# A change to a kernel

A Trainium2 kernel in raw Bass. Each change is traced through the code before it is run; then its result is given, and at the end why.

## The inputs

From the reference program:

~~~python
D_MODEL = 2048
BATCH = 1
SEQ = 256
DEPTH = 2
PLE_DIM = 256
POOL_EXPAND = 2
E_POOL = POOL_EXPAND * D_MODEL
POOL_WINDOWS = (2, 4, 8, 16)
N_POOL_GROUPS = len(POOL_WINDOWS)
G_POOL = E_POOL // N_POOL_GROUPS
N_HEADS = D_MODEL // 128
Q_RANK = 512
KV_RANK = 512
NOPE_DIM = 128
ROPE_DIM = 64
V_DIM = 128
QK_DIM = NOPE_DIM + ROPE_DIM
E_MLA = N_HEADS * V_DIM
ROPE_THETA = 10000.0
Q_BLOCK = 128
SM_SCALE = QK_DIM ** -0.5
NEG_INF = -1e30
EPS = 1e-6
N_POOL_LAYERS = (DEPTH + 1) // 2
N_MLA_LAYERS = DEPTH // 2
MLA_IN_DIM = Q_RANK + KV_RANK + ROPE_DIM + E_MLA
DEPTH_2 = 1
MEM_LEN = 256
HEAD_DIM = 64
A_WIDTH = 3 * D_MODEL // 8
A_HEADS = A_WIDTH // HEAD_DIM
A_PATTERNS = ((128, 1), (512, 4), (2048, 16))
B_WIDTH = D_MODEL // 4
B_HEADS = B_WIDTH // HEAD_DIM
BLOCK_Q = 128
C_HEADS = 4
C_VW = 3 * D_MODEL // 8
C_DV = C_VW // C_HEADS
C_DK = C_DV // 2
C_KW = C_HEADS * C_DK
C_GATE_RANK = 16
C_GATE_TAU = 16.0
C_CHUNK = 64
MIX_WIDTH = A_WIDTH + B_WIDTH + C_VW
def setup_inputs(seed=0):
    out = dict(first_inputs(seed))
    for name, value in second_inputs(seed + 1).items():
        if name != "x":
            out[name + "_2"] = value
    return out
def setup_inputs(seed=0):
    import zlib
    import numpy as np
    out = dict(_drawn_inputs(seed))
    spreads = {}
    factors = {'pool_scale': 2.949,
     'mla_q_norm': 4.87,
     'mla_kv_norm': 3.716,
     'ple_norm': 8.0,
     'mem_norm_2': 8.0,
     'f_bias_2': 64.0,
     'c_gate_b_2': 7.554,
     'c_norm_2': 5.779,
     'norm_cross_2': 8.0,
     'conv_b_2': 38.233,
     'norm_ffn_2': 8.0}
    for name, (base, spread) in spreads.items():
        noise = np.random.default_rng([zlib.crc32(name.encode()), seed]).standard_normal(out[name].shape)
        drawn = base * np.exp(spread * noise) if base else spread * noise
        out[name] = __import__('jax').numpy.asarray(drawn.astype(out[name].dtype))
    for name, factor in factors.items():
        out[name] = (out[name] * factor).astype(out[name].dtype)
    return out
~~~

## The kernel

This version passes the check below. Parts that the changes do not touch are left out, as marked.

~~~python
import math
from collections import namedtuple
from contextlib import ExitStack, contextmanager
import numpy as np
import concourse.bass as bass
from concourse import mybir
F32, F32R, I32 = mybir.dt.float32, mybir.dt.float32r, mybir.dt.int32
ACT = mybir.ActivationFunctionType
ALU = mybir.AluOpType
AXX = mybir.AxisListType.X
D = 2048
T = 256
KT = D // 128
NCH = D // 512
# ... lines 15 to 21 left out
A_H, B_H, C_H, C_DK, C_DV = 12, 8, 4, 96, 192
# ... lines 23 to 31 left out
D_FF = 5504
FKT = D_FF // 128
# ... lines 34 to 40 left out
RAW, RING, LEAD = 8, 4, 3
# ... lines 42 to 47 left out
GAIN_TILES = [
# ... lines 49 to 53 left out
GAIN = {name: 128 * t + sum(n for _, n in tile[:k]) for t, tile in enumerate(GAIN_TILES) for k, (name, _) in enumerate(tile)}
# ... lines 55 to 98 left out
    def at(self, name, k=0):
        v = self.n.get(name, 0) + k
        return self.reg * self.per[name] + v if self.reg is not None and self.per.get(name) else v
# ... lines 102 to 113 left out
def units_of(nkt, width=512):
# ... lines 115 to 118 left out
def build(nc, a, out):
# ... lines 120 to 122 left out
    def S(name):
        if name not in sems:
            sems[name] = ctx.enter_context(nc.semaphore(name))
        return sems[name]
    base = (nc.sbuf_base + 63) // 64 * 64
    limit = nc.sbuf_usable_end
    def at(name, off, shape, dt=F32):
        size = int(np.prod(shape[1:])) * 4
        assert base + off + size <= limit, (name, base + off + size - limit)
        return nc.alloc_sbuf_tensor_at(name, shape, dt, offset=base + off)[:]
# ... lines 133 to 144 left out
    junk = fixed("junk", [128, 512])
    sums = fixed("square_sums", [128, 16, 2, 4])
    ms = fixed("mean_square", [128, 16, 2])
    rt = fixed("root", [128, 16, 2])
    rstd = fixed("rstd", [128, 16, 2])
# ... lines 150 to 152 left out
    def arena(name, off, shape, dt=F32):
        return at(name, A0 + off, shape, dt)
    xh = arena("x_hi", 0, [128, KT, T], F32R)
    xl = arena("x_lo", 16384, [128, KT, T], F32R)
# ... lines 157 to 228 left out
    crow, ncrow = junk[0:B_H, 0:256], junk[0:B_H, 256:512]
# ... lines 230 to 233 left out
    cnb = arena("c_norm", Z0 + 4 * Z_W + 4096, [128, C_DV])
    assert 4096 + 9 * 512 <= 3 * A_W * 4 and 4096 + C_DV * 4 <= 3 * A_W * 4
    gq = arena("gla_q_T", 0, [96, C_H, T])
    gk = arena("gla_k_T", 4096, [96, C_H, T])
    ge = [arena(f"gla_decay{n}", o, [96, C_H, T]) for n, o in enumerate((8192, 26624))]
    gqs = [arena(f"gla_q_decayed{n}", o, [96, C_H, T]) for n, o in enumerate((12288, 32768))]
# ... lines 240 to 245 stand in the diff
    fy = arena("ffn_y", 32768, [128, FKT, T])
    fgs = arena("ffn_gate", 109568, [128, 2, 512])
    fvs = arena("ffn_val", 113664, [128, 2, 512])
    fcv = arena("ffn_conv", 117760, [128, 4, T])
    fyl = arena("ffn_y_lo", 32768, [128, FKT, T], F32R)
    fyh = arena("ffn_y_hi", 76800, [128, FKT, T], F32R)
    fgain = arena("final_gain", 0, [128, D])
    fout = arena("final_out", 8192, [128, 2, D])
# ... lines 254 to 278 left out
    def evacuated(eng, linear):
        for back in (2, 1):
            c = CHUNKS_END[linear] - back
            eng.wait_ge(S(f"mm_free{c % 2}"), c // 2 + 2)
# ... lines 283 to 285 left out
    def chunk_out(eng, linear, c, of=4):
        n = CHUNKS_END[linear] - of + c
        eng.wait_ge(S(f"mm_free{n % 2}"), n // 2 + 2)
# ... lines 289 to 296 left out
    vectors = {"pre0": a["pre_norm"][0], "pre1": a["pre_norm"][1], "ple0": a["ple_norm"][0], "ple1": a["ple_norm"][1],
# ... lines 298 to 312 left out
        before = None
# ... lines 314 to 329 left out
    def _(sp):
        t = Tally()
        def unit(src, kts, width):
            slot = t.n.get("unit", 0) % RAW
            sp.wait_ge(S("w_lo"), t.at("unit", 1))
            if t.reg is not None:
                sp.sem_inc(S("units_begun"), 1)
            n = len(kts) * width
            dst = raw[:, slot, 0:n].rearrange("p (k n) -> p k n", n=width)
            sp.dma_start(dst, src).then_inc(S(f"raw_full{slot}"), 16)
            t.add("unit")
        def chunk(w, nkt, col, width=512):
            for kts in units_of(nkt, width):
                unit(w[:, kts[0]:kts[-1] + 1, bass.ds(col, width)], kts, width)
        def load(dst, src, sem):
            sp.dma_start(dst, src).then_inc(S(sem), 16)
        load(ident, a["c_ident"], "ident_in")
        load_gains(sp, (0,), "rows_in0")
        for tt in range(2):
            load(h[:, tt, :], a["x"][0, tt * 128:(tt + 1) * 128, :], "h_in")
        load(band.rearrange("p w n -> p (w n)"), a["c_band"], "band_in")
        with sp.Fori(0, WB) as g, t.loop(g, WB, unit=UNITS_POOL):
            for half in range(2):
                for c in range(2):
                    chunk(w_pool, KT, g * 1024 + (half * E_POOL + c * 512))
# ... lines 355 to 358 left out
        with sp.Fori(0, 2) as g, t.loop(g, 2, unit=32):
            for c in range(2):
                chunk(w_pout, 32, g * 1024 + c * 512)
        def columns(w, col=0):
            with sp.Fori(0, 2) as g, t.loop(g, 2, unit=16):
                for c in range(2):
                    chunk(w, KT, g * 1024 + (c * 512 + col))
        def layer_end(n):
            for c in range(NCH):
# ... lines 368 to 370 left out
        for c in range(7):
            chunk(w_min, KT, c * MIN_W, MIN_W)
        for c in range(6):
            chunk(w_uq, 4, c * 512)
        with sp.Fori(0, 2) as g, t.loop(g, 2, unit=8):
# ... lines 376 to 379 left out
        for c in range(2):
            chunk(w_ckv, KT, c * 512)
        for col, width in Z_FIRST:
            chunk(w_in2, KT, col, width)
        with sp.Fori(0, 2) as g, t.loop(g, 2, unit=16):
            for c in range(2):
                chunk(w_in2, KT, g * 2 * ZW + (c + 4) * ZW, ZW)
        for col, width in Z_LAST:
            chunk(w_in2, KT, col, width)
        chunk(w_out2, KT, 0)
        def forget_rows(dst, heads, ones_row, sums, sem):
            n = heads.stop - heads.start
            load(dst[ones_row:ones_row + 1].rearrange("o h t -> o (h t)"), a["c_ones"][:, 0:n * T], sem)
            load(dst[1 - ones_row:2 - ones_row].rearrange("o h t -> o (h t)"), sums[heads, :], sem)
        sp.wait_ge(S("at_L"), AT["a"] + 8)
        forget_rows(cq2, slice(0, 8), 0, crow, "forget_q")
        sp.wait_ge(S("at_stage"), AT["b"])
        forget_rows(ck2[:, 4:8, :], slice(0, 4), 1, ncrow, "forget_k0")
        sp.wait_ge(S("at_L"), AT["b"])
        forget_rows(ck2[:, 0:4, :], slice(4, 8), 1, ncrow, "forget_k1")
        for c in range(1, NCH):
            chunk(w_out2, KT, c * 512)
        chunk(w_cq, KT, 0)
        for c in range(NCH):
            chunk(w_co, 4, c * 512)
        with sp.Fori(0, 10) as g, t.loop(g, 10, unit=16):
            chunk(w_up, KT, g * 512 + D_FF)
            chunk(w_up, KT, g * 512)
        chunk(w_up, KT, 5120 + D_FF, 384)
        chunk(w_up, KT, 5120, 384)
# ... lines 410 to 419 stand in the diff
        pe.sem_inc(S("w_used"), RING)
        def take_bank():
            b = t.n.get("bank", 0) % 4
            pe.wait_ge(S(f"t_free{b}"), t.at(f"bank{b}", 1))
            t.add("bank")
            t.add(f"bank{b}")
            return b
# ... lines 427 to 445 left out
        def chunk(xhi, xlo, nkt, width=512, ready=None):
            s = t.n.get("chunk", 0) % 2
            pe.wait_ge(S(f"mm_free{s}"), t.at(f"set{s}", 1))
            units = units_of(nkt, width)
            for kts in units:
                slot = t.n.get("unit", 0) % RING
                pe.wait_ge(S("w_lo"), t.at("unit", RAW + 1))
                for n, k in enumerate(kts):
# ... lines 454 to 457 left out
                    for tt in range(2):
                        tok = slice(tt * 128, tt * 128 + 128)
# ... lines 460 to 468 left out
        def first_chunk(src, source_ready=None, width=512, banks_ready=None):
# ... lines 470 to 474 left out
            def ready(k):
                if k % 2 == 0:
                    if k // 2 + 3 < KT // 2:
# ... lines 478 to 484 left out
            chunk(xh, xl, KT, width, ready)
        def linear(src, source_ready=None, banks_ready=None):
            first_chunk(src, source_ready, banks_ready=banks_ready)
            for _ in range(3):
                chunk(xh, xl, KT)
        def columns(xhi=xh, xlo=xl, nkt=KT, turns=2, ready=None, width=512):
# ... lines 491 to 503 left out
        xpose(h, KT)
# ... lines 505 to 539 left out
        columns(yh, yl, 32, ready=lambda k: pe.wait_ge(S("y_lo"), Y_PIECES.index(k) + 1) if k in Y_PIECES else None)
# ... lines 541 to 550 left out
        for tt in range(2):
# ... lines 552 to 572 left out
        def attention(parts, chunks):
            def step(j, head):
# ... lines 575 to 580 left out
                if head(0):
# ... lines 582 to 590 left out
                    pe.sem_inc(S("heads_begun"), 1)
# ... lines 592 to 655 left out
        for tt in range(2):
# ... lines 657 to 660 left out
        for tt in range(2):
# ... lines 662 to 670 left out
        for _, width in Z_LAST:
            chunk(xh, xl, KT, width)
        attention([DILATED, FORGETTING], "z")
        for hd in range(C_H):
# ... lines 675 to 692 left out
        for tt in range(2):
# ... lines 694 to 711 left out
        for hd in range(C_H):
# ... lines 713 to 734 left out
        def up_turn(width, next_width):
            chunk(xh, xl, KT, width)
            gate_out(width)
            chunk(xh, xl, KT, next_width)
            s = t.n["chunk"] % 2
            to_features(fvs, width, s, t.at(f"set{s}", 1))
        with pe.Fori(0, 9) as g, t.loop(g, 9, unit=16, chunk=2, set0=1, set1=1, bank=4, bank0=1, bank1=1, bank2=1, bank3=1):
            up_turn(512, 512)
        up_turn(512, 384)
        chunk(xh, xl, KT, 384)
# ... lines 745 to 752 left out
        for c in range(NCH):
            chunk(fyh, fyl, FKT, ready=None if c else y_ready)
        assert t.n["unit"] == TOTAL_UNITS and t.n["chunk"] == CHUNKS_END["down"], t.n
    @block.scalar
    def _(act):
        t = Tally()
        def hi(k):
            for _ in range(k):
                u = t.n.get("unit", 0)
                if t.reg is not None or u < TOTAL_UNITS:
                    slot = u % RAW
                    full = 16 * (u // RAW + 1)
                    act.wait_ge(S(f"raw_full{slot}"), t.reg * (t.per["unit"] * 16 // RAW) + full if t.reg is not None else full)
                    act.wait_ge(S("w_used"), t.at("unit", 1))
                    act.activation(w_hi[:, u % RING, :], raw[:, slot, :], ACT.Copy).then_inc(S("w_hi"), 1)
                t.add("unit")
        def chunk(units):
            hi(units)
            s = t.n.get("chunk", 0) % 2
            t.add("chunk")
            act.wait_ge(S("w_used"), t.at("unit", RING - LEAD))
            return s
        def skip(units):
            hi(units)
            t.add("chunk")
        def xpose_hi(dst, nkt, g0=None):
            for g in range(nkt // 2):
                act.wait_ge(S("t_full"), t.at("bank", 1))
                bank = TB(t.n["bank"] % 4)
                if g0 is None:
                    last = act.activation(dst[:, 2 * g:2 * g + 2, :].rearrange("p k n -> p (k n)"), bank, ACT.Copy)
                else:
                    for k in range(2):
                        last = act.activation(dst[:, 2 * g + k, :], bank[:, k * 256:k * 256 + 256], ACT.Copy,
                                              scale=gain[:, g0 + 2 * g + k:g0 + 2 * g + k + 1])
                last.then_inc(S("x_hi"), 1)
                t.add("bank")
        def square(src, dst, scale=1.0, width=512):
            if t.n.get("junk"):
                act.wait_ge(S("junk_written"), t.at("junk"))
            act.activation(junk[:, 0:width], src, ACT.Square, scale=scale, accum_out=dst).then_inc(S("junk_written"), 1)
            t.add("junk")
        def squares(src, slot):
            for tt in range(2):
                for c in range(NCH):
                    square(src[:, tt, c * 512:(c + 1) * 512], sums[:, slot, tt, c:c + 1])
            act.wait_ge(S("junk_written"), t.at("junk"))
            act.sem_inc(S(f"sums{slot}"), 1)
        def first_chunk(g0=None, src=None, slot=None, between=None):
            for g in range(KT // 2):
                xpose_hi(xh[:, 2 * g:2 * g + 2, :], 2, None if g0 is None else g0 + 2 * g)
                hi(1)
                if between:
                    between(g)
                if src is not None:
                    c, tt = g // 2, g % 2
                    square(src[:, tt, c * 512:(c + 1) * 512], sums[:, slot, tt, c:c + 1])
            if src is not None:
                act.wait_ge(S("junk_written"), t.at("junk"))
                act.sem_inc(S(f"sums{slot}"), 1)
# ... lines 813 to 815 left out
            act.wait_ge(S("w_used"), t.at("unit", RING - LEAD))
            if src is not None:
                act.wait_ge(S(f"rstd{slot}"), 1)
            return s
        def root(slot):
            act.wait_ge(S(f"mean_square{slot}"), 1)
            act.activation(rt[:, slot, :], ms[:, slot, :], ACT.Sqrt).then_inc(S(f"root{slot}"), 1)
        def read_out(s, dst, func=ACT.Copy, scale=None, width=512):
# ... lines 824 to 830 stand in the diff
            last = act.activation(dst, TB(b)[src], ACT.Copy)
            if more:
                last = act.activation(more[0], TB(b)[src], ACT.Copy, scale=more[1])
            last.then_inc(S(f"t_free{b}"), 1)
            t.add("bank")
        def gain_columns(tiles):
            b = t.n.get("bank", 0) % 4
            act.wait_ge(S("t_full"), t.at("bank", 1))
            for n in tiles:
                r = sum(x for _, x in GAIN_TILES[n])
                last = act.activation(gain[:, n * 128:n * 128 + r], TB(b)[:, n * 128:n * 128 + r], ACT.Copy)
            last.then_inc(S(f"t_free{b}"), 1)
# ... lines 843 to 849 stand in the diff
        act.wait_ge(S("rope_reduced"), 2)
        act.activation(rc_sin, ang, ACT.Sin)
        act.activation(rc_cos, red, ACT.Sin).then_inc(S("rope_tables"), 1)
        act.wait_ge(S("rstd0"), 1)
        with act.Fori(0, WB) as g, t.loop(g, WB, unit=UNITS_POOL, chunk=6, bank=8):
            for c in range(2):
                read_out(chunk(8), lambda tt: ut[:, tt, c * 512:c * 512 + 512], scale=0)
            for c in range(2):
                read_out(chunk(8), lambda tt: sg[:, tt, c * 512:c * 512 + 512], ACT.Silu, scale=0)
                if c == 0:
                    xpose_hi(plh, 8)
            for c in range(2):
                skip(4)
            for c in range(2):
                for k2 in range(2):
                    b = t.n["bank"] % 4
                    act.wait_ge(S("t_full"), t.at("bank", 1))
                    for k in range(2):
                        f = c * 4 + 2 * k2 + k
                        last = act.activation(y32[:, bass.ds(g * 8 + f, 1), :].rearrange("p o n -> p (o n)"),
                                              TB(b)[:, k * 256:k * 256 + 256], ACT.Copy,
                                              scale=gain[:, bass.ds(g * 8 + (GAIN["pool_scale"] + f), 1)])
# ... lines 872 to 875 left out
        for n in range(6):
            k = slice(Y_PIECES[n], Y_PIECES[n + 1])
            act.activation(yh[:, k, :], y32[:, k, :], ACT.Copy).then_inc(S("y_hi"), 1)
        def mixer_chunk(s, slot, c):
            for tt in range(2):
                square(MM(s, tt), sums[:, slot, tt, c:c + 1])
            read_out(s, lambda tt: outt[:, tt, c * 512:(c + 1) * 512])
        def layer_end(n, slot):
            root(slot)
            for c in range(NCH):
                read_out(chunk(1), lambda tt: proj[:, tt, c * 512:(c + 1) * 512])
            for c in range(NCH):
                s = first_chunk(GAIN[f"ple{n}"], h, slot + 1) if c == 0 else chunk(8)
                act.wait_ge(S("gated"), 4 * n + c + 1)
                read_out(s, lambda tt: sig[:, c % 2, tt, :], ACT.Sigmoid, scale=slot + 1)
        xpose_hi(ph, 2)
        for c in range(NCH):
            mixer_chunk(chunk(16), 1, c)
        layer_end(0, 1)
        s = first_chunk(GAIN["pre1"], h, 3)
        def latent(s, tt, c0, c1, col, slot, part):
            square(MM(s, tt)[:, c0:c1], sums[:, slot, tt, part:part + 1], rstd[:, 3, tt:tt + 1], c1 - c0)
            return act.activation(lat[:, tt, col:col + c1 - c0], MM(s, tt)[:, c0:c1], ACT.Copy, scale=rstd[:, 3, tt:tt + 1])
        for tt in range(2):
# ... lines 900 to 903 left out
        for tt in range(2):
# ... lines 905 to 909 left out
        for tt in range(2):
            latent(s, tt, 0, more, 2 * MIN_W, 5, 1)
            act.activation(kpe[:, tt, :], MM(s, tt)[:, more:more + ROPE], ACT.Copy, scale=rstd[:, 3, tt:tt + 1])
            last = act.activation(gm[:, tt, 0:MIN_W - more - ROPE], MM(s, tt)[:, more + ROPE:MIN_W], ACT.Silu, scale=rstd[:, 3, tt:tt + 1])
        last.then_inc(S(f"mm_free{s}"), 1)
        for c in range(4):
# ... lines 916 to 918 left out
            if c == 2:
                hi(2)
                from_bank(kpt, (slice(0, 64), slice(0, 256)))
                xpose_hi(qlh, 4, GAIN["q_norm"])
# ... lines 923 to 926 left out
        for c in range(6):
            read_out(chunk(2), lambda tt: qt[:, tt, c * 512:(c + 1) * 512], scale=4)
            if c == 0:
                xpose_hi(klh, 4, GAIN["kv_norm"])
# ... lines 931 to 933 left out
        def attention(parts):
            def step(j, head):
                if head(3):
                    s, (at, hd) = slot(j, 3), head(3)
                    act.wait_ge(S("at_PT"), t.at("at", j - 2))
                    act.activation(PTS[s].rearrange("p k n -> p (k n)")[:, 0:at.keys0 + 256], TB(s)[:, 0:at.keys0 + 256], ACT.Copy)\
                       .then_inc(S("at_PTE"), 1)
                if head(0):
                    s, (at, hd) = slot(j, 0), head(0)
                    act.wait_ge(S("at_T"), t.at("at", 1 + j))
                    if at is MLA:
                        act.activation(QP[s], ps[0:ROPE, s, 0:256], ACT.Copy)
                    act.activation(QK[s][0:at.d], TB(s)[0:at.d, :].rearrange("p (m n) -> p m n", m=2), ACT.Copy).then_inc(S("at_TE"), 1)
# ... lines 947 to 956 left out
        xpose_hi(ph, 2)
        for c in range(NCH):
            mixer_chunk(chunk(8) if c else first_chunk(), 6, c)
        layer_end(1, 6)
        for c in range(2):
            read_out(chunk(8) if c else first_chunk(GAIN["mem"], memt, 8), lambda tt: kvm[:, tt, c * 512:(c + 1) * 512], scale=8)
        from_bank(relrow, (slice(0, A_H), slice(0, 384)))
# ... lines 964 to 967 left out
        z_out(first_chunk(GAIN["mix"], h, 9), *Z_FIRST[0])
        act.wait_ge(S("rel_out"), 16)
        for hd in range(A_H):
# ... lines 971 to 973 left out
        for n in range(A_H // 2):
            from_bank(relb[:, 2 * n:2 * n + 2, :].rearrange("p h n -> p (h n)"), (slice(0, 128), slice(0, 512)))
            if n % 2:
                hi(1)
        z_out(chunk(5), *Z_FIRST[2])
        act.wait_ge(S("ones_set"), 2)
        from_bank(glt[0:16, :], (slice(0, 16), slice(0, 256)))
        z_out(chunk(8), *Z_FIRST[3])
        t.add("bank", 2)
        hi(3)
# ... lines 984 to 988 left out
        from_bank(crow, (slice(0, B_H), slice(0, 256)), ncrow, -1.0)
# ... lines 990 to 993 left out
        for col, width in Z_LAST:
# ... lines 995 to 997 left out
        for hd in range(C_H):
            act.wait_ge(S("t_full"), t.at("bank", 1))
            b = t.n["bank"] % 4
            act.activation(gq[:, hd, :], TB(b)[0:C_DK, 0:256], ACT.Copy, scale=C_DK ** -0.5)
            act.activation(gk[:, hd, :], TB(b)[0:C_DK, 256:512], ACT.Copy).then_inc(S(f"t_free{b}"), 1)
# ... lines 1003 to 1009 left out
               .then_inc(S("gla_e"), 1)
        for tt in range(2):
            last = act.activation(mix[:, tt, A_W + B_W:D], z[:, tt, Z_RC:Z_RC + C_VW], ACT.Silu)
        last.then_inc(S("rc_silu"), 1)
        t.add("bank", 2 + 1 + 2 * 7)
        def gla_norm(g):
# ... lines 1016 to 1025 stand in the diff
        act.wait_ge(S("gla_o"), 1)
        first_chunk(between=gla_norm)
        for c in range(1, NCH):
            skip(8)
        products(act, "out2")
        read_out(first_chunk(GAIN["cross"], h, 10), lambda tt: cqt[:, tt, :], scale=10)
        attention([CROSS])
        heads_done(act, "end")
        xpose_hi(xh, 4)
        for c in range(NCH):
            skip(2)
        products(act, "co")
        read_out(first_chunk(GAIN["ffn"], h, 11), lambda tt: fgs[:, tt, :], scale=11)
        def silu_conv(width):
            act.wait_ge(S("conv_done"), t.at("conv", 1))
# ... lines 1041 to 1069 stand in the diff
        t = Tally()
        dve.sem_inc(S("w_lo"), RAW)
        for name in ("mm_free0", "mm_free1", "t_free0", "t_free1", "t_free2", "t_free3"):
            dve.sem_inc(S(name), 1)
        dve.sem_inc(S("gated"), 2)
        dve.sem_inc(S("at_done"), 4)
        dve.sem_inc(S("at_PTE"), 4)
        def link(ins):
            ins.then_inc(S("dve_chain"), 1)
            t.add("chain")
            dve.wait_ge(S("dve_chain"), t.at("chain"))
        def lo(k):
            for _ in range(k):
                u = t.n.get("unit", 0)
                if t.reg is not None or u < TOTAL_UNITS:
                    dve.wait_ge(S("w_hi"), t.at("unit", 1))
                    dve.tensor_tensor(w_lo[:, u % RING, :], raw[:, u % RAW, :], w_hi[:, u % RING, :].bitcast(F32), ALU.subtract)\
                       .then_inc(S("w_lo"), 1)
                t.add("unit")
        def chunk(units):
            lo(units)
            s = t.n.get("chunk", 0) % 2
            t.add("chunk")
            dve.wait_ge(S("w_used"), t.at("unit", RING - LEAD))
            return s
        def skip(units):
            lo(units)
            t.add("chunk")
        def xpose_lo(dst, hi_part, nkt, g0=None):
            for g in range(nkt // 2):
                dve.wait_ge(S("x_hi"), t.at("xh", 1))
                b = t.n["bank"] % 4
                if g0 is None:
                    k = slice(2 * g, 2 * g + 2)
                    last = dve.tensor_tensor(dst[:, k, :].rearrange("p k n -> p (k n)"), TB(b),
                                             hi_part[:, k, :].rearrange("p k n -> p (k n)").bitcast(F32), ALU.subtract)
                else:
                    for k in range(2):
                        c = g0 + 2 * g + k
                        last = dve.scalar_tensor_tensor(dst[:, 2 * g + k, :], TB(b)[:, k * 256:k * 256 + 256], gain[:, c:c + 1],
                                                        hi_part[:, 2 * g + k, :].bitcast(F32), ALU.mult, ALU.subtract)
                last.then_inc(S(f"t_free{b}"), 1)
                t.add("bank")
                t.add("xh")
        def first_chunk(g0=None, slot=None, between=None):
            for g in range(KT // 2):
                k = slice(2 * g, 2 * g + 2)
                xpose_lo(xl[:, k, :], xh[:, k, :], 2, None if g0 is None else g0 + 2 * g)
                lo(1)
# ... lines 1119 to 1125 left out
        def mean(slot, width, cols=NCH):
            link(dve.reduce_sum(ms[:, slot, :], sums[:, slot, :, 0:cols], AXX))
            dve.tensor_scalar(ms[:, slot, :], ms[:, slot, :], 1.0 / width, EPS, ALU.mult, ALU.add).then_inc(S(f"mean_square{slot}"), 1)
        def inverse(slot):
            dve.wait_ge(S(f"root{slot}"), 1)
            dve.reciprocal(rstd[:, slot, :], rt[:, slot, :]).then_inc(S(f"rstd{slot}"), 1)
            dve.wait_ge(S(f"rstd{slot}"), 1)
        def norm(slot, width=D):
            dve.wait_ge(S(f"sums{slot}"), 1)
# ... lines 1135 to 1137 left out
        link(dve.tensor_copy(posf, posi))
        for tt in range(2):
            last = dve.tensor_scalar(ang[:, tt, :], freqs, posf[:, tt:tt + 1], None, ALU.mult)
        link(last)
        ROUND = 1.5 * 2.0 ** 23
        PI = float(np.float32(3.1415925))
        link(dve.tensor_scalar(turns_, ang, 1.0 / (2 * math.pi), None, ALU.mult))
        link(dve.tensor_scalar(turns_, turns_, ROUND, ROUND, ALU.add, ALU.subtract))
        link(dve.scalar_tensor_tensor(ang, turns_, -6.28125, ang, ALU.mult, ALU.add))
        link(dve.scalar_tensor_tensor(ang, turns_, -(2 * math.pi - 6.28125), ang, ALU.mult, ALU.add))
        link(dve.tensor_scalar(red, ang, math.pi / 2, math.pi, ALU.add, ALU.is_gt))
        link(dve.tensor_scalar(red, red, -2 * math.pi, math.pi / 2, ALU.mult, ALU.add))
# ... lines 1150 to 1159 stand in the diff
            for c in range(3):
                skip(8)
            xpose_lo(pll, plh, 8)
            skip(8)
            for c in range(2):
                s = chunk(4)
                if c == 0:
                    for k in range(2):
                        dve.wait_ge(S(f"mm_free{k}"), t.reg * 3 + (t.n["chunk"] - 1) // 2 + 1)
                for tt in range(2):
                    last = dve.tensor_tensor(mxs[:, c, tt, :], MM(s, tt), sg[:, tt, c * 512:(c + 1) * 512], ALU.mult)
                last.then_inc(S(f"mm_free{s}"), 1)
            t.add("bank", 4)
        for n in range(6):
            k = slice(Y_PIECES[n], Y_PIECES[n + 1])
            dve.wait_ge(S("y_hi"), n + 1)
            dve.tensor_tensor(yl[:, k, :], y32[:, k, :], yh[:, k, :].bitcast(F32), ALU.subtract).then_inc(S("y_lo"), 1)
        def columns(turns=2, units=8):
            with dve.Fori(0, turns) as g, t.loop(g, turns, unit=2 * units, chunk=2):
                for c in range(2):
                    skip(units)
        def layer_end(n, slot, mixer):
            evacuated(dve, mixer)
            mean(slot, D)
            inverse(slot)
            def update(c):
                cols = slice(c * 512, c * 512 + 512)
                dve.wait_ge(S("post_gained"), 4 * n + c + 1)
                for tt in range(2):
                    last = dve.scalar_tensor_tensor(h[:, tt, cols], outt[:, tt, cols], rstd[:, slot, tt:tt + 1], h[:, tt, cols],
                                                    ALU.mult, ALU.add)
                last.then_inc(S(f"h_post{n}"), 1)
            update(0)
            skip(1)
            update(1)
            for c in range(3):
                skip(1)
            first_chunk(GAIN[f"ple{n}"], slot + 1, lambda g: update(g + 2) if g < 2 else None)
            evacuated(dve, f"proj{n}")
            for c in range(NCH):
                if c:
                    lo(8)
                    t.add("chunk")
                dve.wait_ge(S("w_used"), t.at("unit", RING - LEAD))
                k = t.n["chunk"] - 1
                dve.wait_ge(S(f"mm_free{k % 2}"), k // 2 + 2)
                if c < NCH - 1:
                    gate_times_proj(c)
                    add_gated(c)
        def gate_times_proj(c):
            for tt in range(2):
                last = dve.tensor_tensor(sig[:, c % 2, tt, :], sig[:, c % 2, tt, :], proj[:, tt, c * 512:(c + 1) * 512], ALU.mult)
            link(last)
# ... lines 1213 to 1217 left out
        def last_gated(g):
            if g == 0:
                gate_times_proj(NCH - 1)
            if g == 1:
                add_gated(NCH - 1)
        def rope(x1, x2, cos, sin, tmp):
            link_all = [dve.tensor_tensor(tmp[0], x1, cos, ALU.mult), dve.tensor_tensor(tmp[1], x2, sin, ALU.mult),
                        dve.tensor_tensor(tmp[2], x2, cos, ALU.mult), dve.tensor_tensor(tmp[3], x1, sin, ALU.mult)]
            link(link_all[-1])
            dve.tensor_tensor(x1, tmp[0], tmp[1], ALU.subtract)
            return dve.tensor_tensor(x2, tmp[2], tmp[3], ALU.add)
        def early_latents():
            chunk_out(dve, "mla_in", 1, of=7)
            chunk_out(dve, "mla_in", 2, of=7)
# ... lines 1232 to 1238 left out
        xpose_lo(pl, ph, 2)
        columns(units=16)
        layer_end(0, 1, "pool_out")
        first_chunk(GAIN["pre1"], 3, last_gated)
        for c in range(1, 7):
            skip(8)
# ... lines 1245 to 1257 left out
        for tt in range(2):
# ... lines 1259 to 1265 left out
        def attention(parts):
            def step(j, head):
# ... lines 1268 to 1280 left out
                if head(1):
# ... lines 1282 to 1284 left out
                    for q, (c0, nk) in enumerate(((0, at.keys0), (at.keys0, 256))):
                        src, dst = ps[:, s, c0:c0 + nk], LG_[s][:, c0:c0 + nk]
                        if at is CROSS:
                            last = dve.tensor_scalar(dst, src, scale, None, ALU.mult)
                        else:
                            mask = relb[:, bass.ds(hd, 1), :].rearrange("p o n -> p (o n)") if at is DILATED else causal
                            last = dve.scalar_tensor_tensor(dst, src, scale, mask[:, 256 - nk:256], ALU.mult, ALU.add)
                    link(last)
                    for q, (c0, nk) in enumerate(((0, at.keys0), (at.keys0, 256))):
                        last = dve.reduce_max(nmx[:, s, q:q + 1], LG_[s][:, c0:c0 + nk], AXX, negate=True)
# ... lines 1295 to 1298 left out
        xpose_lo(pl, ph, 2)
        first_chunk()
        for c in range(1, NCH):
            skip(8)
        layer_end(1, 6, "mla_out")
        first_chunk(GAIN["mem"], 8, last_gated)
        skip(8)
        t.add("bank")
        first_chunk(GAIN["mix"], 9)
        skip(8)
        t.add("bank", A_H // 2)
        skip(8)
        t.add("bank")
        skip(8)
        gate_columns_out(dve)
        link(dve.tensor_tensor(la[:, :, C_KW:C_KW + B_H], z[:, :, Z_FL:Z_FL + B_H], fbias.unsqueeze(1).broadcast_to([128, 2, B_H]), ALU.add))
        for tt in range(2):
# ... lines 1316 to 1320 left out
        link(dve.tensor_scalar(lm, la, 0.0, None, ALU.min))
        dve.scalar_tensor_tensor(la, la, 0.0, lm, ALU.max, ALU.subtract).then_inc(S("gate_abs"), 1)
        lo(3)
        dve.wait_ge(S("gate_exp"), 2)
        link(dve.tensor_tensor(lgd, lm, la, ALU.subtract))
        dve.tensor_scalar(lf8, lgd[:, :, C_KW:C_KW + B_H], 8.0, None, ALU.mult).then_inc(S("log_forget"), 1)
        skip(5)
        t.add("bank")
        skip(8)
        columns(2)
        for _ in Z_LAST:
            skip(8)
        evacuated(dve, "z")
# ... lines 1334 to 1336 left out
        t.add("bank", C_H)
        dve.wait_ge(S("gla_in"), 48)
        def attn_part(tt, lv, first=False):
            dve.wait_ge(S("t_full"), t.at("bank", 1))
            b = t.n["bank"] % 4
            src = TB(b).rearrange("p (h n) -> p h n", h=C_H)
            if first:
                ins = dve.tensor_tensor(gat[:, tt], src, gmask[:, 0, :].unsqueeze(1).broadcast_to([128, C_H, 128]), ALU.mult)
            elif lv == 0:
                ins = dve.tensor_copy(gat[:, 2], src)
            else:
                ins = dve.copy_predicated(gat[:, tt], gmask[:, lv, :].bitcast(I32).unsqueeze(1).broadcast_to([128, C_H, 128]), src)
            ins.then_inc(S(f"t_free{b}"), 1)
            t.add("bank")
        for tt in range(2):
            attn_part(tt, 0, True)
        banks_read(dve, t)
        def decayed(lv):
            dve.wait_ge(S("gla_e"), lv + 1)
            dve.tensor_tensor(gqs[lv % 2], gq, ge[lv % 2], ALU.mult)
            dve.tensor_tensor(gks[lv % 2], gk, ge[lv % 2], ALU.mult).then_inc(S("gla_s"), 1)
# ... lines 1358 to 1362 left out
            for tt in range(2 if lv else 1):
                attn_part(tt, lv)
        dve.wait_ge(S("gla_o"), 1)
        for tt in range(2):
            last = dve.tensor_copy(oc[:, tt], ps[:, 0:4, tt * C_DV:(tt + 1) * C_DV])
        link(last)
        dve.sem_inc(S("gla_out_read"), 1)
# ... lines 1370 to 1376 stand in the diff
                link(dve.reciprocal(cst[:, 2, :], cst[:, 1, :]))
                link(dve.tensor_tensor(oc8, oc8, cst[:, 2, :].unsqueeze(2).broadcast_to([128, 8, C_DV]), ALU.mult))
            if g == 2:
                dve.wait_ge(S("rc_gate"), 1)
                mc = mix[:, :, A_W + B_W:D]
                dve.tensor_tensor(mc, mc, oc.rearrange("p t h n -> p t (h n)"), ALU.mult).then_inc(S("mix_ready"), 1)
        def add_chunk(s, col):
# ... lines 1384 to 1388 left out
        dve.wait_ge(S("w_used"), t.at("unit", RING - LEAD))
        add_chunk(s, 0)
        for c in range(1, NCH):
            add_chunk(chunk(8), c * 512)
        first_chunk(GAIN["cross"], 10)
        attention([CROSS])
        xpose_lo(xl, xh, 4)
        for c in range(NCH):
            add_chunk(chunk(2), c * 512)
        first_chunk(GAIN["ffn"], 11)
        def up_turn(width, tile, then, units=8):
            nt = width // 128
            s = chunk(units)
            for tt in range(2):
                last = dve.tensor_scalar(fvs[:, tt, 0:width], MM(s, tt)[:, 0:width], rstd[:, 11, tt:tt + 1], None, ALU.mult)
            last.then_inc(S(f"mm_free{s}"), 1)
            lo(min(then, 1))
            b0 = t.n["bank"] % 4
            bank = lambda k: TB((b0 + k // 2) % 4)[:, (k % 2) * 256:(k % 2) * 256 + 256]
            col = lambda name, k: gain[:, bass.ds(tile + (GAIN[name] + k), 1)]
            dve.wait_ge(S("t_full"), t.at("bank", 2))
            for k in range(nt):
                last = dve.tensor_scalar(fcv[:, k, :], bank(k), col("conv_w2", k), col("conv_b", k), ALU.mult, ALU.add)
            link(last)
            lo(min(then, 1))
            for k in range(nt):
                last = dve.scalar_tensor_tensor(fcv[:, k, 1:T], bank(k)[:, 0:T - 1], col("conv_w1", k), fcv[:, k, 1:T], ALU.mult, ALU.add)
            link(last)
            lo(min(then, 1))
            for k in range(nt):
                last = dve.scalar_tensor_tensor(fcv[:, k, 2:T], bank(k)[:, 0:T - 2], col("conv_w0", k), fcv[:, k, 2:T], ALU.mult, ALU.add)
                if k == 1:
                    last.then_inc(S(f"t_free{b0}"), 1)
            link(last)
            dve.sem_inc(S(f"t_free{(b0 + 1) % 4}"), 1)
            dve.sem_inc(S("conv_done"), 1)
            t.add("bank", 2)
            t.add("conv")
            if then > 3:
                skip(then - 3)
            dve.wait_ge(S("t_full"), t.at("bank", 2))
            dve.wait_ge(S("conv_silu"), t.at("conv"))
            for k2 in range(2):
                n = min(2, nt - 2 * k2)
                b = t.n["bank"] % 4
                ins = dve.tensor_tensor(fy[:, bass.ds(tile + 2 * k2, n), :], fcv[:, 2 * k2:2 * k2 + n, :],
                                        TB(b)[:, 0:n * 256].rearrange("p (k n) -> p k n", n=256), ALU.mult)
                ins.then_inc(S("y_pairs") if k2 else S(f"t_free{b}"), 1)
                t.add("bank")
            dve.wait_ge(S("y_pairs"), t.at("pair", 1))
            dve.sem_inc(S(f"t_free{b}"), 1)
# ... lines 1440 to 1463 stand in the diff
        Q = {"mla": lambda hd: qt[:, :, bass.ds(hd * 192, 192)], "a": lambda hd: z[:, :, bass.ds(hd * 64 + Z_QA, 64)],
             "b": lambda hd: z[:, :, bass.ds(hd * 64 + Z_QB, 64)]}
        K = {"mla": lambda hd: kv[:, :, bass.ds(hd * 256, 128)], "a": lambda hd: z[:, :, bass.ds(hd * 64 + Z_KA, 64)],
             "b": lambda hd: z[:, :, bass.ds(hd * 64 + Z_KB, 64)]}
        def stage(part, first=None):
            def rows_of(s, hd):
                pool.tensor_copy(QP[s][0:2, :], cq2[:, bass.ds(hd, 1), :].rearrange("p o n -> p (o n)")).then_inc(S("rows_staged"), 1)
# ... lines 1471 to 1486 left out
        def load(dst, src, sem):
            pool.dma_start(dst, src).then_inc(S(sem), 16)
        def layer_end(n):
            products(pool, "pool" if n == 0 else "ukv", 8)
            load(pgain, a["post_norm"][n:n + 1, :].broadcast_to([128, D]), f"post_gain_in{n}")
            pool.wait_ge(S(f"post_gain_in{n}"), 16)
            for c in range(NCH):
                chunk_out(pool, ("pool_out", "mla_out")[n], c)
                cols = slice(c * 512, c * 512 + 512)
                for tt in range(2):
                    last = pool.tensor_tensor(outt[:, tt, cols], outt[:, tt, cols], pgain[:, cols], ALU.mult)
                last.then_inc(S("post_gained"), 1)
        load(posi, a["positions"].rearrange("o (t p) -> p (o t)", p=128), "pos_in")
        load(freqs, a["c_freq"].broadcast_to([128, 32]), "pos_in")
        load_gains(pool, (1, 2, 3), "rows_in1")
        load(causal, a["c_causal"], "causal_in")
        load(ptok, tokens(a["p"][0, 0]), "ple_in0")
        layer_end(0)
        products(pool, "proj0")
        load(ptok, tokens(a["p"][1, 0]), "ple_in1")
        def first_mla(j):
            if j == 0:
                pool.wait_ge(S("q_roped"), 2)
            chunk_out(pool, "ukv", j // 2, of=8)
        stage(MLA, first_mla)
        layer_end(1)
        load(memt, tokens(a["mem_2"][0]), "mem_in")
# ... lines 1514 to 1516 left out
        load(relone, a["c_rel"], "rel_tables")
        load(flip, a["c_flip"], "rel_tables")
        pool.wait_ge(S("ones_set"), 2)
        load(reltab[0:BUCKETS, :], a["rel_table_2"], "rel_tables")
        load(w2a[0:16, :], a["c_gate_w2_2"][0], "hyb_in")
        load(w2a[16:17, :], a["c_gate_b_2"], "hyb_in")
        load(fbias, a["f_bias_2"].broadcast_to([128, B_H]), "hyb_in")
        load(trio, a["c_trio"], "hyb_in")
        stage(DILATED, lambda j: chunk_out(pool, "z", 5, of=13))
        stage(FORGETTING)
        heads_done(pool, "b")
        load(gmask.rearrange("p l n -> p (l n)"), a["c_masks"], "gla_in")
        load(dmat.rearrange("p l n -> p (l n)"), a["c_decay"], "gla_in")
        load(cnb, a["c_norm_2"].broadcast_to([128, C_DV]), "gla_in")
        pool.wait_ge(S("gla_in"), 48)
        pool.wait_ge(S("rc_silu"), 1)
        mc8 = mix[:, :, A_W + B_W:D].rearrange("p t (h n) -> p t h n", n=C_DV)
        for tt in range(2):
            last = pool.tensor_tensor(mc8[:, tt], mc8[:, tt], cnb.unsqueeze(1).broadcast_to([128, C_H, C_DV]), ALU.mult)
# ... lines 1536 to 1541 stand in the diff
        "rel_table_2", "mem_norm_2", "norm_final_2", "norm_mix_2", "w_in_2", "f_bias_2", "c_gate_w2_2", "c_gate_b_2",
        "c_norm_2", "w_out_2", "norm_cross_2", "w_cq_2", "w_ckv_2", "w_co_2", "norm_ffn_2", "w_up_2", "conv_w_2",
        "conv_b_2", "w_down_2"]
def kernel(**inputs):
    import concourse.bacc as bacc
    from concourse.bass_utils import run_bass_kernel_spmd
    nc = bacc.Bacc("TRN2", target_bir_lowering=False, num_devices=1)
# ... lines 1549 to 1557 left out
~~~

## The check

Each version is built for the chip and then run in the instruction-level simulator with its race detector on. The run must end, and the outputs must be finite and agree with the reference within bounds. A version can fail by a data race, a semaphore race, a deadlock, NaN or inf, wrong values, a read of memory that it has not written, or a refusal by the build. The simulator fills memory that was never written with NaN and refuses most reads of bytes that still belong to an earlier tile.

## Change 1, to the kernel above

~~~diff
--- before.py
+++ after.py
@@ -240,6 +240,7 @@
     gks = [arena(f"gla_k_decayed{n}", o, [96, C_H, T]) for n, o in enumerate((16384, 36864))]
     gat = arena("gla_attn", 20480, [128, 3, C_H, 128])
     oc = arena("gla_out", 40960, [128, 2, C_H, C_DV])
+    osq = arena("gla_squares", 32768, [128, 2, C_H, C_DV])
     cst = arena("gla_stats", 47104, [128, 3, 8])
     cqt = arena("cross_q", 32768, [128, 2, 512])
     cot = arena("cross_out", 36864, [128, 2, 512])
@@ -410,10 +411,11 @@
         for c in range(NCH):
             chunk(w_down, FKT, c * 512)
         assert t.n["unit"] == TOTAL_UNITS, t.n
-        for c in range(2):
-            sp.wait_ge(S("final"), c + 1)
-            load(out[0, c * 128:(c + 1) * 128, :], fout[:, c, :], "out_done")
-        sp.wait_ge(S("out_done"), 32)
+        for n in range(4):
+            tt, cols = n // 2, slice(n % 2 * 1024, n % 2 * 1024 + 1024)
+            sp.wait_ge(S("final"), n + 1)
+            load(out[0, tt * 128:(tt + 1) * 128, cols], fout[:, tt, cols], "out_done")
+        sp.wait_ge(S("out_done"), 64)
     @block.tensor
     def _(pe):
         t = Tally()
@@ -824,7 +826,6 @@
             for tt in range(2):
                 last = act.activation(dst(tt), MM(s, tt)[:, 0:width], func, scale=1.0 if scale is None else rstd[:, scale, tt:tt + 1])
             last.then_inc(S(f"mm_free{s}"), 1)
-        hi(LEAD)
         def from_bank(dst, src, *more):
             b = t.n["bank"] % 4
             act.wait_ge(S("t_full"), t.at("bank", 1))
@@ -843,7 +844,10 @@
             t.add("bank")
         gain_columns((0,))
         act.wait_ge(S("t_free0"), 2)
-        xpose_hi(xh, KT, GAIN["pre0"])
+        for g in range(KT // 2):
+            xpose_hi(xh[:, 2 * g:2 * g + 2, :], 2, GAIN["pre0"] + 2 * g)
+            if g in (2, 4, 6):
+                hi(LEAD // 3)
         gain_columns((1, 2, 3))
         squares(h, 0)
         root(0)
@@ -1016,10 +1020,7 @@
             if g == 0:
                 act.wait_ge(S("gla_out_read"), 1)
                 for tt in range(2):
-                    for hd in range(C_H):
-                        square(oc[:, tt, hd, :], cst[:, 0, tt * C_H + hd:tt * C_H + hd + 1], width=C_DV)
-                act.wait_ge(S("junk_written"), t.at("junk"))
-                act.sem_inc(S("gla_squares"), 1)
+                    act.activation(osq[:, tt], oc[:, tt], ACT.Square).then_inc(S("gla_squares"), 1)
             if g == 1:
                 act.wait_ge(S("gla_ms"), 1)
                 act.activation(cst[:, 1, :], cst[:, 0, :], ACT.Sqrt).then_inc(S("gla_root"), 1)
@@ -1041,29 +1042,41 @@
             act.activation(fcv[:, 0:width // 128, :], fcv[:, 0:width // 128, :], ACT.Silu).then_inc(S("conv_silu"), 1)
             t.add("conv")
             t.add("bank", 4)
-        def up_turn(width, next_width):
-            skip(8)
+        def up_turn(width, next_width, units=8):
+            skip(units)
             hi(4)
             silu_conv(width)
             read_out(chunk(4), lambda tt: fgs[:, tt, 0:next_width], scale=11, width=next_width)
         with act.Fori(0, 9) as g, t.loop(g, 9, unit=16, chunk=2, conv=1, bank=4):
             up_turn(512, 512)
-        up_turn(512, 384)
-        for n in range(4):
-            act.wait_ge(S("y_pairs"), 2 * n + 2)
-            act.activation(fyh[:, 8 * n:8 * n + 8, :], fy[:, 8 * n:8 * n + 8, :], ACT.Copy).then_inc(S("fy_hi"), 1)
+        def square_out(c):
+            chunk_out(act, "down", c)
+            for tt in range(2):
+                square(h[:, tt, c * 512:(c + 1) * 512], sums[:, 12, tt, c:c + 1])
+        def y_hi(n):
+            k = slice(8 * n, min(8 * n + 8, FKT))
+            act.wait_ge(S("y_pairs"), min(2 * n + 2, 11))
+            act.activation(fyh[:, k, :], fy[:, k, :], ACT.Copy).then_inc(S("fy_hi"), 1)
+        for n in range(2):
+            y_hi(n)
             hi(2)
+        up_turn(512, 384, 4)
+        for n in range(2, 4):
+            y_hi(n)
+            hi(2)
+        hi(4)
         t.add("chunk")
         hi(3)
         silu_conv(384)
-        act.wait_ge(S("y_pairs"), 11)
         for n in range(4, 6):
-            k = slice(8 * n, min(8 * n + 8, FKT))
-            act.activation(fyh[:, k, :], fy[:, k, :], ACT.Copy).then_inc(S("fy_hi"), 1)
+            y_hi(n)
         for c in range(NCH):
             skip(len(units_of(FKT)) - (0 if c else 3))
-        evacuated(act, "down")
-        squares(h, 12)
+            if c:
+                square_out(c - 1)
+        square_out(NCH - 1)
+        act.wait_ge(S("junk_written"), t.at("junk"))
+        act.sem_inc(S("sums12"), 1)
         root(12)
     @block.vector
     def _(dve):
@@ -1150,10 +1163,12 @@
         link(dve.tensor_tensor(red, red, ang, ALU.add))
         dve.tensor_scalar(red, red, PI, -PI, ALU.min, ALU.max).then_inc(S("rope_reduced"), 1)
         dve.tensor_scalar(ang, ang, PI, -PI, ALU.min, ALU.max).then_inc(S("rope_reduced"), 1)
-        lo(LEAD)
         t.add("bank")
         dve.wait_ge(S("t_free0"), 2)
-        xpose_lo(xl, xh, KT, GAIN["pre0"])
+        for g in range(KT // 2):
+            xpose_lo(xl[:, 2 * g:2 * g + 2, :], xh[:, 2 * g:2 * g + 2, :], 2, GAIN["pre0"] + 2 * g)
+            if g in (2, 4, 6):
+                lo(LEAD // 3)
         t.add("bank")
         norm(0)
         with dve.Fori(0, WB) as g, t.loop(g, WB, unit=UNITS_POOL, chunk=6, bank=8, xh=4):
@@ -1370,7 +1385,10 @@
         oc8 = oc.rearrange("p t h n -> p (t h) n")
         def gla_norm(g):
             if g == 0:
-                dve.wait_ge(S("gla_squares"), 1)
+                for tt in range(2):
+                    dve.wait_ge(S("gla_squares"), tt + 1)
+                    last = dve.reduce_sum(cst[:, 0, tt * C_H:tt * C_H + C_H], osq[:, tt], AXX)
+                link(last)
                 dve.tensor_scalar(cst[:, 0, :], cst[:, 0, :], 1.0 / C_DV, EPS, ALU.mult, ALU.add).then_inc(S("gla_ms"), 1)
             if g == 1:
                 dve.wait_ge(S("gla_root"), 1)
@@ -1440,24 +1458,29 @@
             t.add("pair")
         with dve.Fori(0, 9) as g, t.loop(g, 9, unit=16, chunk=2, chain=3, bank=4, conv=1, pair=1):
             up_turn(512, g * 4, 8)
-        up_turn(512, 36, 8)
         def y_lo(n):
             k = slice(8 * n, min(8 * n + 8, FKT))
             dve.wait_ge(S("fy_hi"), n + 1)
             dve.tensor_tensor(fyl[:, k, :], fy[:, k, :], fyh[:, k, :].bitcast(F32), ALU.subtract).then_inc(S("fy_lo"), 1)
-        for n in range(4):
+        for n in range(2):
             y_lo(n)
             lo(2)
+        up_turn(512, 36, 8, units=4)
+        for n in range(2, 4):
+            y_lo(n)
+            lo(2)
+        lo(4)
         up_turn(384, 40, 3, units=0)
         for n in range(4, 6):
             y_lo(n)
         for c in range(NCH):
             add_chunk(chunk(len(units_of(FKT)) - (0 if c else 3)), c * 512)
         norm(12)
-        dve.wait_ge(S("final_gain_in"), 16)
+        dve.wait_ge(S("final_gained"), NCH)
         for tt in range(2):
-            dve.scalar_tensor_tensor(fout[:, tt, :], h[:, tt, :], rstd[:, 12, tt:tt + 1], fgain, ALU.mult, ALU.mult)\
-               .then_inc(S("final"), 1)
+            for c in range(2):
+                cols = slice(c * 1024, c * 1024 + 1024)
+                dve.tensor_scalar(fout[:, tt, cols], fout[:, tt, cols], rstd[:, 12, tt:tt + 1], None, ALU.mult).then_inc(S("final"), 1)
     @block.gpsimd
     def _(pool):
         t = Tally()
@@ -1536,6 +1559,13 @@
         last.then_inc(S("rc_gate"), 1)
         products(pool, "up")
         load(fgain, a["norm_final_2"].unsqueeze(0).broadcast_to([128, D]), "final_gain_in")
+        pool.wait_ge(S("final_gain_in"), 16)
+        for c in range(NCH):
+            chunk_out(pool, "down", c)
+            cols = slice(c * 512, c * 512 + 512)
+            for tt in range(2):
+                last = pool.tensor_tensor(fout[:, tt, cols], h[:, tt, cols], fgain[:, cols], ALU.mult)
+            last.then_inc(S("final_gained"), 1)
     ctx.close()
 _INS = ["x", "p", "positions", "pre_norm", "post_norm", "pool_w_in", "pool_w_group", "pool_scale", "pool_w_out", "mla_w_in",
         "mla_q_norm", "mla_w_uq", "mla_kv_norm", "mla_w_ukv", "mla_w_out", "ple_norm", "ple_w_gate", "ple_w_proj", "mem_2",
~~~

### Trace

1. The hunks, in order.
- Hunk 1: new `osq`, arena 32768, [128,2,4,192] F32.
- Hunk 2: SP stores `fout` in four halves. `final` is waited for at 1..4, and `out_done` at 64.
- Hunks 3 and 4: ACT's `hi(LEAD)` is removed; one `hi` comes after transpose groups 2, 4 and 6.
- Hunk 5: eight accumulating squares become two `Square` writes into `osq`. `gla_squares` now counts 2.
- Hunk 6: ACT's end of the up projection. `y_hi(0..1)` moves before the tenth turn, the `y_pairs` wait becomes `min(2 * n + 2, 11)`, and the final squares go per chunk.
- Hunk 7: the same spread of `lo` on DVE.
- Hunk 8: DVE sums `osq` into `cst`.
- Hunk 9: DVE's `y_lo` is reordered to match, and the final scaling is done in place in `fout`.
- Hunk 10: Pool multiplies `h` by `fgain` into `fout` and signals `final_gained`.

2. Space and aliases of `osq`. Its size is 2*4*192*4 = 6144 bytes, so it spans 32768..38912. That covers `gqs[1]` (32768..36864) and half of `gks[1]` (36864..40960). `xl` ends at 32768 and `oc` starts at 40960. Can PE still be reading the decayed tensors when ACT writes? ACT waits for `gla_out_read`, which DVE raises after `gla_o` and its copy of the PSUM results. The products of `gqs` and `gks` feed `attn_part`, which DVE has read before that. `cqt` reuses 32768 later, but ACT's g == 1 step waits for `gla_ms`, which comes after both reductions. The suspicion closes.

3. `gla_squares`. ACT's two activations raise it to 1 and then 2. The queue is FIFO, and DVE waits for `tt + 1` before each `reduce_sum`. The output is [128,4] and the input [128,4,192] over X, so all eight columns of `cst[:, 0, :]` are written. `link(last)` orders the in-place scaling behind the reductions. DVE's overwrite of `oc` follows `gla_root`, after ACT's reads. Closed.

4. Start of the kernel. `LEAD // 3` is 1, so units 0, 1, 2 go at groups 2, 4, 6 on both engines. DVE's `lo(1)` at group 2 waits for `w_hi` 1, which ACT raises at its own group 2. ACT needs only a raw unit from SP and the initial `w_used` credit `RING`. SP's first units need the initial `w_lo` credit of 8. No cycle; the total is still three.

5. Unit counts at the end of up. The old ACT order was 16 + 8, then 3. The new one is 2+2, then 4+4+4, which is 16; then 2+2+4, which is 8; then 3. DVE has 2+2, then `chunk(4)`, three `lo(1)` and `skip(5)`, which is 16; then 2+2+4, which is 8. The `w_used` wait of each chunk therefore falls at the same unit index. `y_hi(0)` and `y_hi(1)` wait for 2 and 4 pairs, and the nine loop turns supply nine, so the early move cannot block.

6. Bytes written by each `y_hi`. `fyh` starts at 76800 with 1024 bytes per k.
- n = 0..3: k 0..31, bytes 76800..109568. This stops exactly at `fgs`.
- n = 4: k 32..39, bytes 109568..117760. This is all of `fgs` (109568..113664) and all of `fvs` (113664..117760).
- n = 5: k 40..42, bytes 117760..120832, inside `fcv`.
So n = 4 and n = 5 must wait until the last turn, of width 384, is finished with those tiles.

7. What n = 4 waits for. The removed line is `act.wait_ge(S("y_pairs"), 11)`, which stood before both pieces. The new wait is `min(2 * 4 + 2, 11)` = 10, and for n = 5 it is `min(12, 11)` = 11. Ten pairs mean that the tenth turn has written `fy` k 36..39, which suffices for the source. It says nothing of the eleventh turn. The one other barrier is `silu_conv(384)`, which waits for the eleventh `conv_done`.

8. Does `conv_done` 11 imply that PE has finished reading `fgs` and `fvs`? In DVE's `up_turn` the first two banks (`t_full` at `bank` + 2) feed the convolution, and `conv_done` follows. Then come `t.add("bank", 2)`, a second wait for two more banks, and the multiply that raises `y_pairs`. On PE, `gate_out(width)` precedes `to_features(fvs, width, ...)` in a turn. So the first two banks hold the gate from `fgs`, the next two the value from `fvs`. `conv_done` 11 thus covers the `fgs` read. It does not cover the `fvs` transposes; `y_pairs` 11 does.

9. The 384 turn on PE is in left-out lines (745 to 752). Could their order differ there? DVE runs the same `up_turn` for width 384, with the convolution on the first two banks, and ACT put the 384 gate into `fgs` through `read_out`. So gate banks come first there too, and the value transposes later.

10. Is there another order from PE's `fvs` read to ACT's write? ACT's `hi(3)` comes before `silu_conv` and concerns the first down units. Its `w_used` counts weight units used by matmuls, up to four units back, so it does not reach past the value transposes. DVE's `lo(1)` calls wait only for ACT's `w_hi`. `t_free` of the value banks is given before the transposes, by the previous turn. DVE's write of `fvs` is before `conv_done`, so that pair is ordered; PE's read is not. The two streams are independent processors joined only by semaphores, as the Trainium skill's architecture page states.

11. The conflicting accesses are PE reading `fvs[:, :, 0:384]` (bytes 113664..115200 and 115712..117248) and ACT writing `fyh[:, 36:40, :]` (113664..117760). They share bytes with a read and a write on two engines and no path between them. In time PE may well be done first, since DVE's convolution is long, so values may survive. The ordering is still missing.

12. n = 5 over `fcv`: `y_pairs` 11 is raised by the second multiply of the 384 turn, the last reader of `fcv`. That one is closed.

13. Remaining places. `square_out(c - 1)` waits for `mm_free` of a chunk that DVE adds. ACT has issued that chunk's `hi` units earlier, so no cycle. `fout` (8192..24576) lies over `xh` and `xl`, and Pool writes it after `products(pool, "up")`; the down projection uses `fyh` and `fyl`. Pool reads `h` after `chunk_out`. DVE waits for `final_gained` 4 before scaling in place, and SP's four `final` waits follow DVE's order tt, c. `sums[:, 12]` gets all eight entries before `sums12`.

14. Weighing. Everything closes except ACT's fifth `fyh` piece, which lost its wait for the eleventh pair and is written over `fvs` while PE's last value transposes are unordered with it. The missing edge exists on every schedule, whatever the timing, and no deadlock or build refusal shows earlier. The forecast is a data race between ACT's write and PE's read. The residual doubt is the left-out tail of the PE block.

Verdict before the run: it fails with a data race (chance of passing: 9 in 100).

### Result

The version failed with a data race.

~~~text
RaceCondition: Single-core race (core 0)
WRITE(ffn_y_hi_182) without proper synchronization with prior op READ(ffn_val_179) which is PE instruction #10555, but this WRITE is only synchronized with PE instructions through #10525.
Prior Instruction I-10502 :  PE Matmult out=[dt.float32@ps_set+3200:[[4096, 128], [1, 128]]] in=[dt.float32@identity_53_set:[[128, 128], [1, 128]], dt.float32@ffn_val_179_set+768:[[1024, 128], [1, 128]]] start_tensor_calc=True stop_tensor_calc=True is_transpose=True tile_size=(128, 128) tile_position=(0, 0)  update:S[t_full]++1
Current Instruction I-14576 : ACT Activation wait:S[y_pairs]>=10 out=[dt.float32r@ffn_y_hi_182_set+8192:[[11008, 128], [1, 2048]]] in=[dt.float32@ffn_y_177_set+8192:[[11008, 128], [1, 2048]], 0, 1, 0] func=ActivationFunctionType.Copy  update:S[fy_hi]++1
~~~

## Trying a fix

Steps 7, 8 and 11 found it: `ffn_y_hi_182` at element 8192 is `fyh` k = 32, piece n = 4, waiting for `y_pairs` 10. I-10502, PE #10555, reads `ffn_val_179` at 768, `tt` 1, third column block. PE is ordered only through #10525; pair 11 is required.

~~~diff
--- before.py
+++ after.py
@@ -1056,5 +1056,5 @@
         def y_hi(n):
             k = slice(8 * n, min(8 * n + 8, FKT))
-            act.wait_ge(S("y_pairs"), min(2 * n + 2, 11))
+            act.wait_ge(S("y_pairs"), 2 * n + 2 if n < 4 else 11)
             act.activation(fyh[:, k, :], fy[:, k, :], ACT.Copy).then_inc(S("fy_hi"), 1)
         for n in range(2):
~~~

Pieces 4 and 5 now both wait for pair 11, which follows the value transposes. Pieces 0 to 3 stay early and end at byte 109568, where `fgs` starts. DVE raises pair 11 before it waits for `fy_hi` 5, and ACT has issued `silu_conv(384)` by then, so no cycle appears. The remaining risk is a second fault after this point, in the per-chunk squares, Pool's gain products or the halved stores; their waits look complete. Chance of passing: 91 in 100.

The patched version passed the check.

The run confirms the cause: with piece 4 held until pair 11, no further fault shows in the checker; the patched version was not run on a chip. The patch cures the fault and changes no other line. It gives up only the overlap of piece 4's copy with the value half of the eleventh turn. The printed code shows no other place to mend. The pass covers the change's other hunks only together.

## Why change 1 failed

A write over a reused tile must be ordered after the last reads and writes of the bytes it covers; a wait for the copy's source need not supply that. The rule is in the code and the message; the Trainium skill's architecture page adds that unsynchronised access to the same memory is a real hazard. Before the change, one wait for all the pairs stood ahead of both late pieces. On a chip PE may finish first, but nothing ensures it; not run.

The trace in hindsight. Steps 6 to 8 decided it, and they hold. Step 9 inferred the order of the last PE turn from DVE's `up_turn`, as those PE lines are left out; step 8 likewise leaned on the name `gate_out`, whose body is not printed. The message, an unordered transpose read of `ffn_val`, settles both as far as `fvs` goes; that `conv_done` covers the last read of `fgs` stays inferred. The pass of the patched version settles, for the checker, the doubts closed in steps 2 to 5, 12 and 13. Step 11's "values may survive" is a guess; not run. The trace named no second fault, and the run showed none.

To carry over. When a wait shared by several copies is moved into a per-piece formula, list every tile the destination of each piece overlaps and check that its wait, or another order in the code, also covers the last reads and writes of the shared bytes, not only the readiness of its source.
